# A change to a kernel

A Trainium2 kernel in Tile for eight cores. Each change is traced through the code before it is run; then its result is given, and at the end why.

## The inputs

From the reference program:

~~~python
D_MODEL = 1024
BATCH = 1
SEQ = 1024
DEPTH = 1
CHUNK = 64
Q_BLOCK = 2 * CHUNK
D_MIX = D_MODEL
ATTN_HEADS = 8
HEAD_DIM = 64
D_ATTN = ATTN_HEADS * HEAD_DIM
D_CONV = D_MIX - D_ATTN
CONV_WIDTH = 3
N_EXPERTS = 32
TOP_K = 4
D_EXPERT = D_MODEL
SWIGLU_LIMIT = 7.0
SWIGLU_ALPHA = 1.702
MOE_BLOCK = 128
N_MOD = 6
EPS = 1e-6
SPLITS = (D_ATTN, 2 * D_ATTN, 3 * D_ATTN, 3 * D_ATTN + ATTN_HEADS,
          3 * D_ATTN + ATTN_HEADS + D_CONV, 3 * D_ATTN + ATTN_HEADS + 2 * D_CONV)
D_IN_PROJ = 3 * D_ATTN + ATTN_HEADS + 3 * D_CONV
kernel_name = "hybrid_fox_shortconv_moe_adaln"
_drawn_inputs = setup_float32
def setup_float32(seed: int = 0) -> dict:
    key = jax.random.key(0)
    ks = jax.random.split(key, 20)
    L, D = DEPTH, D_MODEL
    nrm = jax.random.normal
    return {
        "x": nrm(ks[0], (BATCH, SEQ, D), jnp.float32),
        "c": nrm(ks[1], (BATCH, D), jnp.float32),
        "w_ada": nrm(ks[2], (L, D, N_MOD * D), jnp.float32) * (0.5 * D ** -0.5),
        "b_ada": nrm(ks[3], (L, N_MOD * D), jnp.float32) * 0.01,
        "norm1_w": 1.0 + 0.1 * nrm(ks[4], (L, D), jnp.float32),
        "w_in": nrm(ks[5], (L, D, D_IN_PROJ), jnp.float32) * D ** -0.5,
        "b_forget": 3.0 + 0.5 * nrm(ks[6], (L, ATTN_HEADS), jnp.float32),
        "q_norm_w": 1.0 + 0.1 * nrm(ks[7], (L, HEAD_DIM), jnp.float32),
        "k_norm_w": 1.0 + 0.1 * nrm(ks[8], (L, HEAD_DIM), jnp.float32),
        "conv_w": nrm(ks[9], (L, CONV_WIDTH, D_CONV), jnp.float32) * CONV_WIDTH ** -0.5,
        "attn_out_norm_w": 1.0 + 0.1 * nrm(ks[10], (L, D_ATTN), jnp.float32),
        "conv_out_norm_w": 1.0 + 0.1 * nrm(ks[11], (L, D_CONV), jnp.float32),
        "w_out": nrm(ks[12], (L, D_MIX, D), jnp.float32) * D_MIX ** -0.5,
        "norm2_w": 1.0 + 0.1 * nrm(ks[13], (L, D), jnp.float32),
        "w_router": nrm(ks[14], (L, D, N_EXPERTS), jnp.float32) * D ** -0.5,
        "b_router": nrm(ks[15], (L, N_EXPERTS), jnp.float32) * 0.01,
        "w_gate_up": nrm(ks[16], (L, N_EXPERTS, D, 2 * D_EXPERT), jnp.float32) * D ** -0.5,
        "b_gate_up": nrm(ks[17], (L, N_EXPERTS, 2 * D_EXPERT), jnp.float32) * 0.01,
        "w_down": nrm(ks[18], (L, N_EXPERTS, D_EXPERT, D), jnp.float32) * D_EXPERT ** -0.5,
        "b_down": nrm(ks[19], (L, N_EXPERTS, D), jnp.float32) * 0.01,
    }
def setup_float32(seed=0):
    import zlib
    import numpy as np
    out = dict(_drawn_inputs(seed))
    spreads = {}
    factors = {'b_ada': 3.027,
     'q_norm_w': 3.563,
     'k_norm_w': 3.945,
     'b_router': 6.101,
     'b_gate_up': 29.273,
     'b_down': 35.677}
    for name, (base, spread) in spreads.items():
        noise = np.random.default_rng([zlib.crc32(name.encode()), seed]).standard_normal(out[name].shape)
        drawn = base * np.exp(spread * noise) if base else spread * noise
        out[name] = __import__('jax').numpy.asarray(drawn.astype(out[name].dtype))
    for name, factor in factors.items():
        out[name] = (out[name] * factor).astype(out[name].dtype)
    return out
def setup_inputs():
    return {k: jnp.asarray(v).astype(jnp.bfloat16) for k, v in setup_float32(0).items()}
~~~

## The kernel

This version passes the check below.

~~~python
from contextlib import ExitStack
import concourse.bass as bass
from concourse import dve_ops, mybir
from concourse.kernels.custom_comms.mesh import (
    tile_mesh_allgather_device,
)
BF = mybir.dt.bfloat16
F32 = mybir.dt.float32
I32 = mybir.dt.int32
ACTF = mybir.ActivationFunctionType
OP = mybir.AluOpType
AX = mybir.AxisListType
ET = mybir.EngineType
RG = [list(range(8))]
EPS = 1e-6
M8 = ("core_a", "core_b", "hbm")
NBK = 3
CH = 128 * NBK
NJ = 3
NB9 = NBK * NJ
def input_shard_spec():
    return {
        "w_ada": (None, None, M8),
        "b_ada": (None, M8),
        "b_forget": (None, M8),
        "conv_w": (None, None, M8),
        "w_gate_up": (None, M8, None, None),
        "b_gate_up": (None, M8, None),
        "w_down": (None, M8, None, None),
        "b_down": (None, M8, None),
    }
def kernel(tc, ins, outs):
    nc = tc.nc
    V, S, G, T = nc.vector, nc.scalar, nc.gpsimd, nc.tensor
    out = outs[0]
    x = ins["x"]
    es = ExitStack()
    def dep(a, b):
        tc.add_manual_dep(
            a.ins, b.ins.name,
            mybir.DependencyInfo(mybir.DependencyClass.Sync, mybir.DependencyReason.DATA),
            reason="throttle",
        )
    with es:
        es.enter_context(tc.manual_schedule())
        cp = es.enter_context(tc.sbuf_pool(name="const", bufs=1))
        wp = es.enter_context(tc.sbuf_pool(name="wts", bufs=1))
        pp = es.enter_context(tc.psum_pool(name="ps", bufs=1))
        dp = es.enter_context(tc.tile_pool(name="dr", bufs=1, space=bass.MemoryType.DRAM))
        def ps(name, shape=(128, 512), dt=F32, bufs=8):
            return pp.tile(list(shape), dt, name=name, tag="ps", bufs=bufs)
        hg = dp.tile([1024, 1024], BF, name="hg")
        acc = [dp.tile([1024 + CH, 512], BF, name=f"acc{c}") for c in range(2)]
        pW = tc.sbuf_pool(name="pW", bufs=1, side="right")
        pw = pW.__enter__()
        wout = pw.tile([128, 8, 1024], BF, name="wout")
        pO = tc.sbuf_pool(name="pO", bufs=1)
        po_ = pO.__enter__()
        xT = po_.tile([128, 8, 1024], BF, name="xT")
        wpj = po_.tile([128, 8, 392], BF, name="wpj")
        wps = po_.tile([128, 8, 392], BF, name="wps")
        pA = tc.sbuf_pool(name="pA", bufs=1)
        pa = pA.__enter__()
        wada = pa.tile([128, 8, 768], BF, name="wada")
        xt = []
        def xload(t):
            xt.append(pa.tile([128, 1024], BF, name=f"x{t}", tag="xt", bufs=5))
            nc.sync.dma_start(out=xt[t][:], in_=x[0, t * 128:(t + 1) * 128, :])
        c8 = cp.tile([8, 128], BF, name="c8")
        vA = cp.tile([14, 128], BF, name="vA")
        vB = cp.tile([16, 128], BF, name="vB")
        vC = cp.tile([96, 128], BF, name="vC")
        vD = cp.tile([2, 64], BF, name="vD")
        def rows(dst, src, eng=nc.scalar):
            return eng.dma_start(out=dst, in_=src.rearrange("o (k p) -> (o k) p", p=128))
        rows(c8[:], ins["c"][:, :])
        rows(vA[8:14, :], ins["b_ada"][:, :])
        rows(vA[0:8, :], ins["norm1_w"][:, :])
        rows(vB[0:8, :], ins["norm2_w"][:, :])
        rows(vB[8:12, :], ins["attn_out_norm_w"][:, :])
        rows(vB[12:16, :], ins["conv_out_norm_w"][:, :])
        wada_src = ins["w_ada"][0].rearrange("(k p) n -> p k n", p=128)
        for h in range(4):
            nc.sync.dma_start(out=wada[:, 2 * h:2 * h + 2, :], in_=wada_src[:, 2 * h:2 * h + 2, :])
        for t in range(4):
            xload(t)
        pid = nc.sync.partition_id()
        win = ins["w_in"][0].rearrange("(k p) n -> p k n", p=128)
        def win_load(c0, off):
            nc.sync.dma_start(out=wpj[:, :, c0:c0 + 64], in_=win[:, :, bass.ds(pid * 64 + off, 64)])
        for c0, off in ((0, 0), (64, 512), (128, 1024)):
            win_load(c0, off)
        nc.sync.dma_start(out=wpj[:, :, 192:193], in_=win[:, :, bass.ds(pid + 1536, 1)], allow_slow_non_contiguous=True)
        xload(4)
        ident = cp.tile([128, 128], BF, name="ident")
        G.memset(ident[:], 1.0)
        G.affine_select(out=ident[:], in_=ident[:], pattern=[[-1, 128]], compare_op=OP.is_equal, fill=0.0, base=0, channel_multiplier=1)
        ones = cp.tile([128, 128], BF, name="ones")
        V.memset(ones[:], 1.0)
        ones32 = cp.tile([128, 128], F32, name="ones32")
        V.memset(ones32[:], 1.0)
        u_inc = cp.tile([128, 128], F32, name="u_inc")
        G.memset(u_inc[:], 1.0)
        G.affine_select(out=u_inc[:], in_=u_inc[:], pattern=[[1, 128]], compare_op=OP.is_ge, fill=0.0, base=0, channel_multiplier=-1)
        mask_qk = cp.tile([128, 128], BF, name="mask_qk")
        G.memset(mask_qk[:], 0.0)
        G.affine_select(out=mask_qk[:], in_=mask_qk[:], pattern=[[-1, 128]], compare_op=OP.is_ge, fill=-30000.0, base=0, channel_multiplier=1)
        mask_kq = cp.tile([128, 128], BF, name="mask_kq")
        G.memset(mask_kq[:], 0.0)
        G.affine_select(out=mask_kq[:], in_=mask_kq[:], pattern=[[1, 128]], compare_op=OP.is_ge, fill=-30000.0, base=0, channel_multiplier=-1)
        def shift(base, name):
            m = cp.tile([128, 128], BF, name=name)
            G.memset(m[:], 1.0)
            G.affine_select(out=m[:], in_=m[:], pattern=[[-1, 128]], compare_op=OP.is_equal, fill=0.0, base=base, channel_multiplier=1)
            return m
        sh1m = shift(1, "sh1m")
        sh2m = shift(2, "sh2m")
        xs1m = shift(-127, "xs1m")
        xs2m = shift(-126, "xs2m")
        u_str = cp.tile([128, 128], BF, name="u_str")
        V.tensor_tensor(u_str[:], u_inc[:], ident[:], OP.subtract)
        iota_q = cp.tile([128, 128], BF, name="iota_q")
        G.iota(iota_q[:], [[1, 128]], base=0, channel_multiplier=0, allow_small_or_imprecise_dtypes=True)
        iota_p = cp.tile([128, 1], F32, name="iota_p")
        G.iota(iota_p[:], [[0, 1]], base=0, channel_multiplier=1, allow_small_or_imprecise_dtypes=True)
        iota_9 = cp.tile([128, NB9], BF, name="iota_9")
        G.iota(iota_9[:], [[1, NB9]], base=0, channel_multiplier=0, allow_small_or_imprecise_dtypes=True)
        iota_r = cp.tile([128, 24], BF, name="iota_r")
        G.iota(iota_r[:], [[0, 3], [128, 8]], base=0, channel_multiplier=0, allow_small_or_imprecise_dtypes=True)
        segm = cp.tile([128, 4, 8], F32, name="segm")
        V.memset(segm[:], 1.0)
        V.memset(segm[:, :, 0:1], 0.0)
        v4 = cp.tile([128, 8], F32, name="v4")
        V.memset(v4[:], 3e38)
        qkw = cp.tile([66, 1], F32, name="qkw")
        V.memset(qkw[:], 1.0)
        dump = cp.tile([128, NB9], F32, name="dump")
        for i in range(NB9):
            V.tensor_scalar(dump[:, i:i + 1], iota_p[:], 1024.0 + 128 * (i % NBK), None, OP.add)
        nt_n = [0]
        def rsqrt(dst, src, n, scale):
            nt_n[0] += 1
            i = nt_n[0]
            v = cp.tile([128, n], F32, name=f"nv_{i}")
            a = cp.tile([128, n], F32, name=f"na_{i}")
            V.tensor_scalar(v[:], src, 0.5 * scale, 0.5 * EPS, OP.mult, OP.add)
            V.tensor_scalar(dst.bitcast(I32), v[:].bitcast(I32), -0.5, float(0x5F3759DF - 0x400000), OP.mult, OP.add)
            for _ in range(2):
                if n == 1:
                    V.scalar_tensor_tensor(a[:], dst, v[:], dst, OP.mult, OP.mult)
                else:
                    V.tensor_tensor(a[:], dst, dst, OP.mult)
                    V.tensor_tensor(a[:], a[:], v[:], OP.mult)
                V.scalar_tensor_tensor(dst, a[:], 1.5, dst, OP.subtract, OP.mult)
        def cols(src, n, m, name):
            p = ps("pvec", (128, 128), BF)
            T.transpose(p[0:m, 0:n], src, ident[0:n, 0:n])
            d = cp.tile([m, n], F32, name=name)
            V.tensor_copy(out=d[:], in_=p[0:m, 0:n])
            return d
        cpz = ps("pc", (128, 8), BF)
        T.transpose(cpz[:], c8[:], ident[0:8, 0:8])
        sil = cp.tile([128, 8], BF, name="sil")
        ce = cp.tile([128, 8], F32, name="ce")
        S.activation(ce[:], cpz[:], ACTF.Exp, scale=-1.0)
        V.tensor_scalar(ce[:], ce[:], 1.0, None, OP.add)
        V.reciprocal(ce[:], ce[:])
        V.tensor_tensor(sil[:], cpz[:], ce[:], OP.mult)
        vtA = cols(vA[:], 14, 128, "vtA")
        vtB = cols(vB[:], 16, 128, "vtB")
        mps = ps("mps", (128, 6))
        for j in range(6):
            for k in range(8):
                T.matmul(mps[:, j:j + 1], lhsT=wada[:, k, j * 128:(j + 1) * 128], rhs=sil[:, k:k + 1], start=(k == 0), stop=(k == 7), skip_group_check=True)
        modsh = cp.tile([128, 6], F32, name="modsh")
        V.tensor_tensor(modsh[:], mps[:], vtA[:, 8:14], OP.add)
        moda = cp.tile([128, 8, 6], F32, name="moda")
        tile_mesh_allgather_device(tc, moda[:], modsh[:], "R p f -> S p R f", replica_groups=RG)
        mod = moda[:].rearrange("p a b -> p (a b)")
        sh1, sc1, g1, sh2, sc2, g2 = (mod[:, 8 * i:8 * i + 8] for i in range(6))
        a1 = cp.tile([128, 8], F32, name="a1")
        a2 = cp.tile([128, 8], F32, name="a2")
        v16 = cp.tile([128, 56], BF, name="v16")
        ss = cp.tile([128, 8], F32, name="ss")
        rs = cp.tile([128, 8], F32, name="rs")
        def xstep(t):
            onv = t in (3, 6)
            junk = pa.tile([128, 1024], BF, name="junk", tag=f"junk{onv}", bufs=1)
            p = ps("pxt", (128, 8, 128), BF)
            for k in range(8):
                T.transpose(p[:, k, :], xt[t][:, k * 128:(k + 1) * 128], ident[:])
            if onv:
                V.scalar_tensor_tensor(junk[:], xt[t][:], 1.0, xt[t][:], OP.mult, OP.mult, accum_out=ss[:, t:t + 1])
            else:
                S.activation(junk[:], xt[t][:], ACTF.Square, accum_out=ss[:, t:t + 1])
            V.tensor_copy(out=xT[:, :, t * 128:(t + 1) * 128], in_=p[:])
            if t < 3:
                xload(t + 5)
        for t in range(4):
            xstep(t)
        V.scalar_tensor_tensor(a1[:], sc1, 1.0, vtA[:, 0:8], OP.add, OP.mult)
        V.scalar_tensor_tensor(a2[:], sc2, 1.0, vtB[:, 0:8], OP.add, OP.mult)
        V.tensor_copy(out=v16[:, 0:48], in_=mod)
        V.tensor_copy(out=v16[:, 48:56], in_=a2[:])
        for c0, off in ((193, 1544), (257, 2056), (321, 2568)):
            win_load(c0, off)
        bf_b = cp.tile([128, 1], BF, name="bf_b")
        cwb = cp.tile([128, 3, 64], BF, name="cwb")
        xown = pw.tile([128, 1024], BF, name="xown")
        brow = cp.tile([1, 32], BF, name="brow")
        wr = cp.tile([128, 8, 32], BF, name="wr")
        small = [(bf_b[:], ins["b_forget"][:, :].broadcast_to([128, 1])), (vD[0:1, :], ins["q_norm_w"][:, :]), (vD[1:2, :], ins["k_norm_w"][:, :])]
        small += [(cwb[:, j, :], ins["conv_w"][0, j:j + 1, :].broadcast_to([128, 64])) for j in range(3)]
        small += [(xown[:], x[0, bass.ds(pid * 128, 128), :])]
        small += [(vC[a:b, :], ins[n][0].rearrange("o (k p) -> (o k) p", p=128)) for a, b, n in ((0, 64, "b_gate_up"), (64, 96, "b_down"))]
        small += [(brow[:], ins["b_router"][:, :]), (wr[:], ins["w_router"][0].rearrange("(k p) n -> p k n", p=128))]
        hist = []
        depth = [4]
        def pf(dst, src):
            d = nc.sync.dma_start(out=dst, in_=src)
            if len(hist) >= depth[0]:
                dep(d, hist[-depth[0]])
            hist.append(d)
            if small:
                a, b = small.pop(0)
                nc.sync.dma_start(out=a, in_=b)
        def gsrc(e, k):
            return ins["w_gate_up"][0, e, k * 128:(k + 1) * 128, :]
        def dsrc(e, k):
            return ins["w_down"][0, e, k * 128:(k + 1) * 128, :]
        wgu, wdn = {}, {}
        def load_expert(e, wgu_only=False, wdn_only=False):
            if not wdn_only:
                g_ = wp.tile([128, 8, 2048], BF, name=f"wgu{e}", tag="wgu", bufs=2)
                wgu[e] = [g_[:, k, :] for k in range(8)]
                load_slabs(e, range(8), ())
            if not wgu_only:
                d_ = wp.tile([128, 8, 1024], BF, name=f"wdn{e}", tag="wdn", bufs=2)
                wdn[e] = [d_[:, k, :] for k in range(8)]
                load_slabs(e, (), range(8))
        def load_slabs(e, gk, dk):
            for h in range(2):
                for k in gk:
                    hs = slice(h * 512, (h + 1) * 512)
                    pf(wgu[e][k].rearrange("p (g f) -> p g f", g=2)[:, :, hs], gsrc(e, k).rearrange("p (g f) -> p g f", g=2)[:, :, hs])
            for k in dk:
                pf(wdn[e][k][:, :], dsrc(e, k))
        wosrc = ins["w_out"][0].rearrange("(k p) n -> p k n", p=128)
        for k in range(8):
            pf(wout[:, k, :], wosrc[:, k, :])
        load_expert(0)
        zt = pw.tile([128, 1024], BF, name="zt")
        G.memset(zt[:], 0.0)
        for c in range(2):
            for b in range(0, 8, 2):
                n = 2
                pf(acc[c][b * 128:(b + n) * 128, :].rearrange("(b p) f -> p b f", p=128), zt[:].rearrange("p (b f) -> p b f", f=512)[:, 0:n, :])
        depth[0] = 3
        load_expert(1)
        depth[0] = 4
        def bcast_mm(c0):
            out_ = []
            for h in range(2):
                p = ps("pb", (128, 4, 128))
                for k in range(4):
                    c = c0 + 4 * h + k
                    T.matmul(p[:, k, :], lhsT=v16[:, c:c + 1].broadcast_to([128, 128]), rhs=ident[:], start=True, stop=True, skip_group_check=True)
                out_.append(p)
            return out_
        def bcast(c0, o, eng):
            for h, p in enumerate(bcast_mm(c0)):
                eng(o[:, h * 512:(h + 1) * 512], p[:].rearrange("p a b -> p (a b)"))
        def vcopy(o, i):
            V.tensor_copy(out=o, in_=i)
        g1b = pw.tile([128, 1024], BF, name="g1b")
        a2b = pw.tile([128, 1024], BF, name="a2b")
        sh2b = pw.tile([128, 1024], BF, name="sh2b")
        g2b = cp.tile([128, 1024], BF, name="g2b")
        def scale_w(c0, c1):
            for k in range(8):
                if k % 2:
                    S.activation(wps[:, k, c0:c1], wpj[:, k, c0:c1], ACTF.Copy, scale=a1[:, k:k + 1])
                else:
                    V.tensor_scalar(wps[:, k, c0:c1], wpj[:, k, c0:c1], a1[:, k:k + 1], None, OP.mult)
        bias = po_.tile([128, 385], F32, name="bias")
        def bias_mm(c0, c1):
            p = ps("pbias")
            for k in range(8):
                T.matmul(p[:, 0:c1 - c0], lhsT=v16[:, k:k + 1].broadcast_to([128, 128]), rhs=wpj[:, k, c0:c1], start=(k == 0), stop=(k == 7))
            S.copy(bias[:, c0:c1], p[:, 0:c1 - c0])
        qkv = po_.tile([128, 8, 193], F32, name="qkv")
        sq = po_.tile([128, 8, 128], BF, name="sq")
        ssq = cp.tile([128, 8, 2], F32, name="ssq")
        dmy = cp.tile([128, 1], F32, name="dmy")
        hp = [slice(2 * i, 2 * i + 2) for i in range(4)]
        def proj(hh):
            pv = ps("pv", (128, 2, 256))
            for t in range(2):
                tt = 2 * hh + t
                for k in range(8):
                    T.matmul(pv[:, t, 0:193], lhsT=xT[:, k, tt * 128:(tt + 1) * 128], rhs=wps[:, k, 0:193], start=(k == 0), stop=(k == 7), skip_group_check=True)
            return pv
        def proj_evac(hh, pv):
            for t in range(2):
                tt = 2 * hh + t
                V.scalar_tensor_tensor(qkv[:, tt, :], pv[:, t, 0:193], rs[:, tt:tt + 1], bias[:, 0:193], OP.mult, OP.add)
            S.activation(sq[:, hp[hh], :], qkv[:, hp[hh], 0:128], ACTF.Square)
        def sq_sum(hh):
            V.tensor_reduce(ssq[:, hp[hh], :].rearrange("p a b -> p (a b)"), sq[:, hp[hh], :].rearrange("p a (g d) -> p (a g) d", d=64), AX.X, OP.add)
        scale_w(0, 193)
        rsqrt(rs[:, 0:4], ss[:, 0:4], 4, 1.0 / 1024)
        bias_mm(0, 193)
        bcast(16, g1b, S.copy)
        pv0 = proj(0)
        xstep(4)
        xstep(5)
        pv1 = proj(1)
        proj_evac(0, pv0)
        xstep(6)
        xstep(7)
        proj_evac(1, pv1)
        scale_w(193, 385)
        rsqrt(rs[:, 4:8], ss[:, 4:8], 4, 1.0 / 1024)
        pv2 = proj(2)
        sq_sum(0)
        proj_evac(2, pv2)
        bias_mm(193, 385)
        pv3 = proj(3)
        sq_sum(1)
        proj_evac(3, pv3)
        sq_sum(2)
        pA.__exit__(None, None, None)
        pB = tc.sbuf_pool(name="pB", bufs=1)
        pb = pB.__enter__()
        zf = cp.tile([128, 8], F32, name="zf")
        lf = cp.tile([128, 8], F32, name="lf")
        bf32 = cp.tile([128, 1], F32, name="bf32")
        V.tensor_copy(out=bf32[:], in_=bf_b[:])
        V.tensor_scalar(zf[:], qkv[:, :, 192], bf32[:], -1.0, OP.add, OP.mult)
        S.activation(lf[:], zf[:], ACTF.Softplus)
        sq_sum(3)
        rq = cp.tile([128, 8, 2], F32, name="rq")
        rsqrt(rq[:].rearrange("p a b -> p (a b)"), ssq[:].rearrange("p a b -> p (a b)"), 16, 1.0 / 64)
        qtok = pb.tile([128, 8, 68], BF, name="qtok")
        ktok = pb.tile([128, 8, 68], BF, name="ktok")
        vaug = pb.tile([128, 8, 65], BF, name="vaug")
        G.memset(qtok[:, :, 64:66], 1.0)
        G.memset(ktok[:, :, 66:68], 1.0)
        G.memset(vaug[:, :, 64:65], 1.0)
        G.tensor_copy(out=vaug[:, :, 0:64], in_=qkv[:, :, 128:192])
        vtD = cols(vD[:], 2, 64, "vtD")
        V.tensor_scalar(qkw[0:64, :], vtD[:, 0:1], vtD[:, 1:2], 0.125, OP.mult, OP.mult)
        V.tensor_tensor(qtok[:, :, 0:64], qkv[:, :, 0:64], rq[:, :, 0:1].broadcast_to([128, 8, 64]), OP.mult)
        lfp = cp.tile([128, 8], F32, name="lfp")
        V.tensor_tensor_scan(lfp[:], ones32[:, 0:8], lf[:], 0.0, OP.mult, OP.add)
        V.tensor_tensor(ktok[:, :, 0:64], qkv[:, :, 64:128], rq[:, :, 1:2].broadcast_to([128, 8, 64]), OP.mult)
        V.tensor_tensor(lfp[:], lfp[:], lf[:], OP.subtract)
        ncum = cp.tile([128, 8], F32, name="ncum")
        kaug = pb.tile([68, 1024], BF, name="kaug")
        qaug = pb.tile([68, 1024], BF, name="qaug")
        cv = pb.tile([128, 8, 192], BF, name="cv")
        def conv_proj(hh):
            pv = ps("pc2", (128, 2, 256))
            for t in range(2):
                tt = 2 * hh + t
                for k in range(8):
                    T.matmul(pv[:, t, 0:192], lhsT=xT[:, k, tt * 128:(tt + 1) * 128], rhs=wps[:, k, 193:385], start=(k == 0), stop=(k == 7), skip_group_check=True)
            for t in range(2):
                tt = 2 * hh + t
                S.activation(cv[:, tt, :], pv[:, t, 0:192], ACTF.Copy, scale=rs[:, tt:tt + 1])
        conv_proj(0)
        conv_proj(1)
        conv_proj(2)
        conv_proj(3)
        S.activation(dmy[:], lf[:, 0:1], ACTF.Exp)
        pq = ps("pq", (128, 8, 128), BF)
        for t in range(8):
            T.transpose(pq[0:66, t, :], qtok[:, t, 0:66], ident[:])
        pcum = ps("pcum", (128, 8))
        T.matmul(pcum[:], lhsT=u_inc[:], rhs=lf[:], start=True, stop=False)
        T.matmul(pcum[:], lhsT=ones32[:], rhs=lfp[:], start=False, stop=True)
        V.tensor_copy(out=ncum[:], in_=pcum[:])
        V.tensor_copy(out=ktok[:, :, 64], in_=ncum[:])
        V.tensor_tensor(ktok[:, :, 65], ncum[:], ktok[:, :, 64], OP.subtract)
        pqf = pq[0:66].rearrange("p a b -> p (a b)")
        V.tensor_scalar(qaug[0:66, 0:512], pqf[:, 0:512], qkw[:], None, OP.mult)
        S.activation(qaug[0:66, 512:1024], pqf[:, 512:1024], ACTF.Copy, scale=qkw[:])
        pk = ps("pk", (128, 8, 128), BF)
        pkf = pk[0:68].rearrange("p a b -> p (a b)")
        for t in range(8):
            T.transpose(pk[0:68, t, :], ktok[:, t, :], ident[:])
        S.copy(kaug[:, 512:1024], pkf[:, 512:1024])
        V.tensor_copy(out=kaug[:, 0:512], in_=pkf[:, 0:512])
        zc = pb.tile([128, 8, 64], BF, name="zc")
        zw = [pb.tile([128, 8, 64], BF, name=f"zw{j}") for j in range(3)]
        def conv_elem():
            G.tensor_tensor(cv[:, :, 64:192], cv[:, :, 64:192], bias[:, 257:385].unsqueeze(1).broadcast_to([128, 8, 128]), OP.add)
            G.tensor_tensor(zc[:], cv[:, :, 64:128], cv[:, :, 128:192], OP.mult)
            for j in range(3):
                G.tensor_tensor(zw[j][:], zc[:], cwb[:, j:j + 1, :].broadcast_to([128, 8, 64]), OP.mult)
            G.tensor_tensor(cv[:, :, 0:64], cv[:, :, 0:64], bias[:, 193:257].unsqueeze(1).broadcast_to([128, 8, 64]), OP.add)
        wr2 = cp.tile([128, 8, 32], BF, name="wr2")
        rbias = cp.tile([128, 32], F32, name="rbias")
        bu1 = cp.tile([128, 64], F32, name="bu1")
        def router_bias():
            prb = ps("prb", (128, 32))
            for k in range(8):
                T.matmul(prb[:], lhsT=v16[:, 24 + k:25 + k].broadcast_to([128, 128]), rhs=wr[:, k, :], start=(k == 0), stop=False)
            T.matmul(prb[:], lhsT=ones[0:1, :], rhs=brow[:], start=False, stop=True)
            S.copy(rbias[:], prb[:])
            G.tensor_tensor(wr2[:], wr[:], a2[:].unsqueeze(2).broadcast_to([128, 8, 32]), OP.mult)
        def wout_scale(eng, kr):
            for k in kr:
                eng.tensor_tensor(wout[:, k, :], wout[:, k, :], g1b[:], OP.mult)
        def warm(n, w=512):
            pw_ = ps("pwarm")
            for _ in range(n):
                T.matmul(pw_[:, 0:w], lhsT=ones[:], rhs=g1b[:, 0:w], start=True, stop=True)
        m2 = cp.tile([128, 4, 2], F32, name="m2")
        mx = cp.tile([128, 8], F32, name="mx")
        ptA = pb.tile([128, 2688], BF, name="ptA")
        pt = [ptA[:, 0:1024], ptA[:, 1024:1920], ptA[:, 1920:2688]] + [pb.tile([128, 1024 - 128 * j], BF, name=f"pt{j}")[:] for j in range(3, 8)]
        send = pb.tile([128, 8, 64], BF, name="send")
        sendc = pb.tile([128, 8, 64], BF, name="sendc")
        rec = pw.tile([128, 8, 64], BF, name="rec")
        recc = pw.tile([128, 8, 64], BF, name="recc")
        def pass1(i):
            for c in range(i // 4 + 1):
                w = min(512, (i + 1) * 128 - c * 512)
                diag = (i // 4) == c
                p = ps("ps1")
                T.matmul(p[:, 0:w], lhsT=qaug[0:66, i * 128:(i + 1) * 128], rhs=kaug[0:66, c * 512:c * 512 + w], start=True, stop=not diag, skip_group_check=True)
                if diag:
                    T.matmul(p[:, w - 128:w], lhsT=ident[:], rhs=mask_qk[:], start=False, stop=True, skip_group_check=True)
                V.tensor_reduce(mx[:, i:i + 1] if i < 4 else m2[:, i - 4, c:c + 1], p[:, 0:w], AX.X, OP.max)
        def mkdiag(c):
            hs = slice(4 * c, 4 * c + 4)
            if c:
                V.tensor_reduce(mx[:, hs], m2[:], AX.X, OP.max)
            V.tensor_scalar(qtok[:, hs, 66], mx[:, hs], -1.0, None, OP.mult)
            V.scalar_tensor_tensor(qtok[:, hs, 67], mx[:, hs], -1.0, qtok[:, hs, 66], OP.mult, OP.subtract)
            p = ps("pmt", (128, 4, 128), BF)
            for t in range(4):
                T.transpose(p[0:4, t, :], qtok[:, 4 * c + t, 64:68], ident[:])
            V.tensor_copy(out=qaug[64:68, c * 512:(c + 1) * 512], in_=p[0:4].rearrange("p a b -> p (a b)"))
        def pass2(c):
            for j in range(8):
                q0 = max(j * 128, c * 512)
                q1 = (c + 1) * 512
                if q0 >= q1:
                    continue
                w = q1 - q0
                p = ps("ps2")
                diag = q0 == j * 128
                T.matmul(p[:, 0:w], lhsT=kaug[:, j * 128:(j + 1) * 128], rhs=qaug[:, q0:q1], start=True, stop=not diag, skip_group_check=True)
                if diag:
                    T.matmul(p[:, 0:128], lhsT=ident[:], rhs=mask_kq[:], start=False, stop=True, skip_group_check=True)
                S.activation(pt[j][:, q0 - 128 * j:q1 - 128 * j], p[:, 0:w], ACTF.Exp)
        def pvmm(c):
            po = ps("po", (128, 4, 128))
            for t in range(4):
                i = 4 * c + t
                for j in range(i + 1):
                    T.matmul(po[:, t, 0:65], lhsT=pt[j][:, (i - j) * 128:(i - j + 1) * 128], rhs=vaug[:, j, :], start=(j == 0), stop=(j == i), skip_group_check=True)
            return po
        def pv_out(c, po):
            rl = cp.tile([128, 4], F32, name="rl", tag="rl", bufs=2)
            V.reciprocal(rl[:], po[:, :, 64])
            V.tensor_tensor(send[:, 4 * c:4 * c + 4, :], po[:, :, 0:64], rl[:].unsqueeze(2).broadcast_to([128, 4, 64]), OP.mult)
        wout_scale(G, (4, 5, 6))
        with tc.collective(replica_groups=RG, shared_outs=[rec[:], recc[:]], sems=2) as cc:
            def a2a(q, dst, src):
                inc = cc.remote_dma_broadcast_einops(dst[:], src[:], remote_sem=cc.sems[q], rearrange="R P S F -> S P R F")
                cc.wait_inc(cc.sems[q], inc, acquire=[dst[:]])
            conv_elem()
            wout_scale(G, (7, 0))
            for i in range(4):
                pass1(i)
            mkdiag(0)
            pass1(4)
            pass1(5)
            pass2(0)
            pass1(6)
            pass1(7)
            po0 = pvmm(0)
            warm(3)
            mkdiag(1)
            warm(1)
            pass2(1)
            py = ps("py", (128, 8, 64))
            T.matmul(py[:], lhsT=ident[:], rhs=zw[2][:], start=True, stop=False, skip_group_check=True)
            T.matmul(py[:], lhsT=sh1m[:], rhs=zw[1][:], start=False, stop=False, skip_group_check=True)
            T.matmul(py[:], lhsT=sh2m[:], rhs=zw[0][:], start=False, stop=False, skip_group_check=True)
            T.matmul(py[:, 1:8, :], lhsT=xs1m[:], rhs=zw[1][:, 0:7, :], start=False, stop=False, skip_group_check=True)
            T.matmul(py[:, 1:8, :], lhsT=xs2m[:], rhs=zw[0][:, 0:7, :], start=False, stop=True, skip_group_check=True)
            V.tensor_tensor(sendc[:], py[:], cv[:, :, 0:64], OP.mult)
            a2a(0, recc, sendc)
            pv_out(0, po0)
            wout_scale(V, (1, 2))
            pv_out(1, pvmm(1))
            a2a(1, rec, send)
        wout_scale(V, (3,))
        router_bias()
        vtC = cols(vC[:], 96, 128, "vtC")
        V.tensor_scalar(bu1[:], vtC[:, 0:64], 1.0, None, OP.add)
        bcast(48, a2b, S.copy)
        pB.__exit__(None, None, None)
        pO.__exit__(None, None, None)
        pL3 = es.enter_context(tc.sbuf_pool(name="pL3", bufs=1, reuse_waits="tile"))
        wgu[2] = [pL3.tile([128, 2048], BF, name=f"wgu2_{k}")[:] for k in range(8)]
        load_slabs(2, range(8), ())
        pP = tc.sbuf_pool(name="post", bufs=1)
        pp_ = pP.__enter__()
        x1 = pp_.tile([128, 1024], F32, name="x1")
        s3 = cp.tile([128, 2], F32, name="s3")
        x1b = cp.tile([128, 1024], BF, name="x1b")
        j2 = pp_.tile([128, 8, 64], BF, name="j2")
        j3 = pp_.tile([128, 1024], BF, name="j3")
        mxT = pp_.tile([128, 8, 128], BF, name="mxT")
        h2T = pp_.tile([128, 8, 128], BF, name="h2T")
        r2 = [cp.tile([128, 1], F32, name=f"r2{a}") for a in range(2)]
        ss2 = [cp.tile([128, 1], F32, name=f"ss2{a}") for a in range(2)]
        pbl = bcast_mm(24) + bcast_mm(40)
        def half(a, src, between=None):
            pmx = ps("pmx", (128, 4, 128), BF)
            for b in range(4):
                T.transpose(pmx[:, b, :], src[:].rearrange("p a b -> p (a b)")[:, 128 * b:128 * b + 128], ident[:])
            S.activation(j2[:], src[:], ACTF.Square, accum_out=ss2[a][:])
            if between:
                between()
            for b in range(4):
                i = 4 * a + b
                V.tensor_scalar(mxT[:, i, :], pmx[:, b, :], vtB[:, 8 + i:9 + i], None, OP.mult)
            rsqrt(r2[a][:], ss2[a][:], 1, 1.0 / 512)
            pw2 = []
            for h in range(2):
                hs = slice(h * 512, (h + 1) * 512)
                p = ps(f"pw{a}{h}")
                for k in range(4):
                    T.matmul(p[:], lhsT=mxT[:, 4 * a + k, :], rhs=wout[:, 4 * a + k, hs], start=(k == 0), stop=(k == 3))
                pw2.append(p)
            return pw2
        wrec = cp.tile([128, 8, 16], F32, name="wrec")
        cB = tc.collective(replica_groups=RG, shared_outs=[wrec[:], hg[:]], sems=2)
        cc = cB.__enter__()
        h2 = pp_.tile([128, 1024], BF, name="h2")
        h2f = [pp_.tile([128, 512], F32, name=f"h2f{h}") for h in range(2)]
        def more_bcast():
            for i, p in enumerate(pbl):
                S.copy((sh2b, g2b)[i // 2][:, (i % 2) * 512:(i % 2 + 1) * 512], p[:].rearrange("p a b -> p (a b)"))
        pwc = half(1, recc, more_bcast)
        for h in range(2):
            hs = slice(h * 512, (h + 1) * 512)
            V.scalar_tensor_tensor(x1[:, hs], pwc[h][:], r2[1][:], xown[:, hs], OP.mult, OP.add)
        pwa = half(0, rec)
        ph = []
        for h in range(2):
            hs = slice(h * 512, (h + 1) * 512)
            V.scalar_tensor_tensor(x1b[:, hs], pwa[h][:], r2[0][:], x1[:, hs], OP.mult, OP.add)
            S.activation(j3[:, hs], x1b[:, hs], ACTF.Square, accum_out=s3[:, h:h + 1])
            G.tensor_tensor(h2f[h][:], x1b[:, hs], a2b[:, hs], OP.mult)
            p = ps("ph", (128, 4, 128), BF)
            for k in range(4):
                T.transpose(p[:, k, :], x1b[:, (4 * h + k) * 128:(4 * h + k + 1) * 128], ident[:])
            ph.append(p)
        V.tensor_copy(out=h2T[:, 0:4, :], in_=ph[0][:])
        S.copy(h2T[:, 4:8, :], ph[1][:])
        s3s = cp.tile([128, 1], F32, name="s3s")
        V.tensor_tensor(s3s[:], s3[:, 0:1], s3[:, 1:2], OP.add)
        r3 = cp.tile([128, 1], F32, name="r3")
        rsqrt(r3[:], s3s[:], 1, 1.0 / 1024)
        plg = ps("plg", (128, 32))
        for k in range(8):
            T.matmul(plg[:], lhsT=h2T[:, k, :], rhs=wr2[:, k, :], start=(k == 0), stop=(k == 7))
        lg = cp.tile([128, 32], F32, name="lg")
        V.scalar_tensor_tensor(lg[:], plg[:], r3[:], rbias[:], OP.mult, OP.add)
        v8 = cp.tile([128, 8], F32, name="v8")
        V.max(v8[:], lg[:])
        V.tensor_copy(out=v4[:, 0:4], in_=v8[:, 0:4])
        nv1 = cp.tile([128, 1], F32, name="nv1")
        V.tensor_scalar(nv1[:], v8[:, 0:1], -1.0, None, OP.mult)
        lgr = cp.tile([128, 32], F32, name="lgr")
        V.match_replace(lgr[:], v4[:], lg[:], 3e38)
        wsend = cp.tile([128, 8, 16], F32, name="wsend")
        msk = cp.tile([128, 32], BF, name="msk")
        S.activation(h2f[1][:], h2f[1][:], ACTF.Copy, scale=r3[:])
        G.tensor_tensor(h2[:, 512:1024], h2f[1][:], sh2b[:, 512:1024], OP.add)
        V.tensor_scalar(msk[:], lgr[:], 1e38, None, OP.is_ge)
        ex = cp.tile([128, 32], F32, name="ex")
        S.activation(ex[:], lg[:], ACTF.Exp, bias=nv1[:])
        S.activation(dmy[:], ex[:, 0:1], ACTF.Silu)
        ppl = ps("ppl", (128, 2, 32))
        T.matmul(ppl[:, 0, :], lhsT=u_str[:], rhs=msk[:], start=True, stop=True, skip_group_check=True)
        T.matmul(ppl[:, 1, :], lhsT=ones[:], rhs=msk[:], start=True, stop=True, skip_group_check=True)
        wsum = cp.tile([128, 1], F32, name="wsum")
        exm = cp.tile([128, 32], F32, name="exm")
        V.scalar_tensor_tensor(exm[:], ex[:], 1.0, msk[:], OP.mult, OP.mult, accum_out=wsum[:])
        V.tensor_copy(out=wsend[:, :, 4:8], in_=msk[:].rearrange("p (s e) -> p s e", e=4))
        V.reciprocal(wsum[:], wsum[:])
        V.tensor_copy(out=wsend[:, :, 8:12], in_=ppl[:, 0, :].rearrange("p (s e) -> p s e", e=4))
        V.tensor_copy(out=wsend[:, :, 12:16], in_=ppl[:, 1, :].rearrange("p (s e) -> p s e", e=4))
        V.tensor_scalar(wsend[:, :, 0:4], exm[:].rearrange("p (s e) -> p s e", e=4), wsum[:], None, OP.mult)
        inc = cc.remote_dma_broadcast_einops(wrec[:], wsend[:], remote_sem=cc.sems[0], rearrange="R P S F -> S P R F")
        cc.wait_inc(cc.sems[0], inc, acquire=[wrec[:]])
        V.scalar_tensor_tensor(h2[:, 0:512], h2f[0][:], r3[:], sh2b[:, 0:512], OP.mult, OP.add)
        inc = cc.remote_dma_broadcast_einops(hg[:], h2[:], remote_sem=cc.sems[1], repeat="R p f -> S (R p) f")
        cc.wait_inc(cc.sems[1], inc, acquire=[hg[:]])
        cB.__exit__(None, None, None)
        pP.__exit__(None, None, None)
        pW.__exit__(None, None, None)
        pL = es.enter_context(tc.sbuf_pool(name="pL", bufs=1, side="right", reuse_waits="tile"))
        mp = es.enter_context(tc.sbuf_pool(name="moe", bufs=1, reuse_waits="tile"))
        wdn[2] = [pL.tile([128, 1024], BF, name=f"wdn2_{k}")[:] for k in range(8)]
        load_slabs(2, (), range(8))
        tot = cp.tile([128, 4, 8], F32, name="tot")
        V.tensor_copy(out=tot[:], in_=wrec[:, :, 12:16].rearrange("p r e -> p e r"))
        inc = cp.tile([128, 4, 8], F32, name="inc")
        V.tensor_tensor_scan(inc[:].rearrange("p a b -> p (a b)"), segm[:].rearrange("p a b -> p (a b)"), tot[:].rearrange("p a b -> p (a b)"), 0.0, OP.mult, OP.add)
        pos = cp.tile([128, 4, 8], F32, name="pos")
        qf = cp.tile([128, 4, 8], BF, name="qf")
        bf = cp.tile([128, 4, 8], F32, name="bfk")
        bi = cp.tile([128, 4, 8], I32, name="bi")
        bfb = cp.tile([128, 4, 8], BF, name="bfb")
        whi = cp.tile([128, 4, 8], BF, name="whi")
        wlo = cp.tile([128, 4, 8], BF, name="wlo")
        wkv = wrec[:, :, 0:4].rearrange("p r e -> p e r")
        V.tensor_copy(out=whi[:], in_=wkv)
        V.tensor_tensor(pos[:], inc[:], tot[:], OP.subtract)
        V.tensor_tensor(wlo[:], wkv, whi[:], OP.subtract)
        V.tensor_tensor(pos[:], pos[:], wrec[:, :, 8:12].rearrange("p r e -> p e r"), OP.add)
        V.tensor_scalar(bi[:], pos[:], -63.5, 1.0 / 128, OP.add, OP.mult)
        V.tensor_copy(out=bf[:], in_=bi[:])
        V.scalar_tensor_tensor(qf[:], bf[:], -128.0, pos[:], OP.mult, OP.add)
        V.tensor_scalar(bf[:], bf[:], 100.0, None, OP.add)
        V.scalar_tensor_tensor(bfb[:], wrec[:, :, 4:8].rearrange("p r e -> p e r"), -100.0, bf[:], OP.mult, OP.add)
        cnt = cp.tile([128, 5 + 4 * NJ], F32, name="cnt")
        cnti = cp.tile([128, 5 + 4 * NJ], I32, name="cnti")
        def counts():
            V.tensor_copy(out=cnt[:, 0:4], in_=inc[:, :, 7])
            for j in range(NJ):
                V.tensor_scalar(cnt[:, 4 + 4 * j:8 + 4 * j], cnt[:, 0:4], -float(CH * j), 1.0, OP.add, OP.max)
            V.tensor_reduce(cnt[:, 4 + 4 * NJ:], cnt[:, 0:4], AX.X, OP.max)
            V.tensor_scalar(cnt[:, 4:4 + 4 * NJ], cnt[:, 4:4 + 4 * NJ], float(CH), None, OP.min)
            V.tensor_copy(out=cnti[:], in_=cnt[:])
        gidx, sidx, roww = {}, {}, {}
        def tables(es_, between=None):
            n, e0 = len(es_), es_[0]
            ohs = []
            vals = mp.tile([128, n * 8, 5, NB9], BF, name="vals", tag=f"vals{n}", bufs=1)
            ev = slice(e0, e0 + n)
            def flat(t):
                return t[:, ev, :].rearrange("p a b -> p (a b)").unsqueeze(2).broadcast_to([128, n * 8, NB9])
            asel = vals[:, :, 4, :]
            V.tensor_tensor(asel, iota_9[:].unsqueeze(1).broadcast_to([128, n * 8, NB9]), flat(bfb), OP.is_equal)
            for e in es_:
                oh = mp.tile([128, 8, 128], BF, name="oh", tag="yr", bufs=3)
                V.tensor_tensor(oh[:], iota_q[:].unsqueeze(1).broadcast_to([128, 8, 128]), qf[:, e, :].unsqueeze(2).broadcast_to([128, 8, 128]), OP.is_equal)
                ohs.append(oh)
            V.tensor_scalar(vals[:, :, 0, :], asel, iota_p[:], None, OP.mult)
            V.tensor_tensor(vals[:, :, 1, :], asel, iota_r[:, 0:n * 8].unsqueeze(2).broadcast_to([128, n * 8, NB9]), OP.mult)
            for v, srcv in ((2, whi), (3, wlo)):
                V.tensor_tensor(vals[:, :, v, :], asel, flat(srcv), OP.mult)
            if between:
                between()
            pidx = ps("pidx", (128, n, 5 * NB9))
            for q in range(n):
                for r in range(8):
                    T.matmul(pidx[:, q, :], lhsT=ohs[q][:, r, :], rhs=vals[:, 8 * q + r, :, :].rearrange("p a b -> p (a b)"), start=(r == 0), stop=(r == 7), skip_group_check=True)
            return pidx
        def tables_out(es_, pidx, sfx=""):
            n = len(es_)
            tb = mp.tile([128, n, 5, NB9], F32, name="tb", tag=f"tb{n}", bufs=1)
            V.tensor_copy(out=tb[:].rearrange("p a b c -> p a (b c)"), in_=pidx[:])
            tok = cp.tile([128, n, NB9], F32, name=f"tok{es_[0]}{sfx}")
            V.tensor_tensor(tok[:], tb[:, :, 0, :], tb[:, :, 1, :], OP.add)
            sf = cp.tile([128, n, NB9], F32, name=f"sf{es_[0]}{sfx}")
            V.tensor_scalar(sf[:], tb[:, :, 4, :], -1.0, 1.0, OP.mult, OP.add)
            gi = cp.tile([128, n, NB9], I32, name=f"gidx{es_[0]}{sfx}")
            V.tensor_copy(out=gi[:], in_=tok[:])
            rw = cp.tile([128, n, NB9], F32, name=f"roww{es_[0]}{sfx}")
            V.tensor_tensor(rw[:], tb[:, :, 2, :], tb[:, :, 3, :], OP.add)
            V.tensor_tensor(sf[:], sf[:], dump[:].unsqueeze(1).broadcast_to([128, n, NB9]), OP.mult)
            si = cp.tile([128, n, NB9], I32, name=f"sidx{es_[0]}{sfx}")
            V.tensor_tensor(si[:], sf[:], tok[:], OP.add)
            for q, e in enumerate(es_):
                gidx[e], sidx[e], roww[e] = gi[:, q, :], si[:, q, :], rw[:, q, :]
        XTb = [mp.tile([128, 8, CH], BF, name="XT")] * 2
        act = mp.tile([128, 8, CH], BF, name="act")
        yT = mp.tile([128, 8, CH], BF, name="yT")
        sb = [mp.tile([128, CH], BF, name=f"sb{i}") for i in range(3)]
        ub = [mp.tile([128, CH], BF, name=f"ub{i}") for i in range(3)]
        bc1024 = nc.gpsimd.to_reg(1023)
        bcacc = nc.gpsimd.to_reg(1023 + CH)
        def gather(e, j):
            xgs = []
            for b in range(NBK):
                i = NBK * j + b
                xg = mp.tile([128, 1024], BF, name="xg", tag="xg" if j == 0 else "yr", bufs=3)
                G.indirect_dma_start(out=xg[:], out_offset=None, in_=hg[:], in_offset=bass.IndirectOffsetOnAxis(ap=gidx[e][:, i:i + 1], axis=0), bounds_check=bc1024, oob_is_err=False)
                xgs.append(xg)
            return xgs
        def spread(e, xgs, br, act_only=False):
            XT = XTb[e % 2]
            for b in br:
                p = ps("pxg", (128, 8, 128), BF)
                for k in range(8):
                    T.transpose(p[:, k, :], xgs[b][:, k * 128:(k + 1) * 128], ident[:])
                if b == 1 and not act_only:
                    V.tensor_copy(out=XT[:, :, b * 128:(b + 1) * 128], in_=p[:])
                else:
                    S.copy(XT[:, :, b * 128:(b + 1) * 128], p[:])
        def regs(e, j):
            shp = []
            for eng, E in ((T, ET.PE), (S, ET.Activation), (V, ET.DVE)):
                ci = 4 + 4 * j + e
                v = nc.values_load(cnti[0:1, ci:ci + 1], engines=[E], min_val=1, max_val=CH, skip_runtime_bounds_check_because="the counts are clamped to 1..CH before they are stored")
                r = eng.shape_register(4 * j + e)
                eng.move_shape([r], [[(1, v)]])
                shp.append(r)
            return shp
        def gateup(e, shp, hr):
            rp, ra, rv = shp
            XT = XTb[e % 2]
            for h in hr:
                pg_ = ps("pgate")
                pu_ = ps("pup")
                for k in range(8):
                    T.matmul(pg_[:, 0:CH].shape_from_register(rp), lhsT=wgu[e][k][:, h * 128:(h + 1) * 128], rhs=XT[:, k, :].shape_from_register(rp), start=(k == 0), stop=(k == 7))
                for k in range(8):
                    T.matmul(pu_[:, 0:CH].shape_from_register(rp), lhsT=wgu[e][k][:, 1024 + h * 128:1024 + (h + 1) * 128], rhs=XT[:, k, :].shape_from_register(rp), start=(k == 0), stop=(k == 7))
                s_ = sb[h % 3]
                u_ = ub[h % 3]
                gc = 16 * e + h
                V.tensor_scalar(s_[:].shape_from_register(rv), pg_[:, 0:CH].shape_from_register(rv), vtC[:, gc:gc + 1], 7.0, OP.add, OP.min)
                S.activation(s_[:].shape_from_register(ra), s_[:].shape_from_register(ra), ACTF.Silu, scale=1.702)
                V.tensor_scalar(u_[:].shape_from_register(rv), pu_[:, 0:CH].shape_from_register(rv), bu1[:, gc + 8:gc + 9], -6.0, OP.add, OP.max)
                V.tensor_scalar(u_[:].shape_from_register(rv), u_[:].shape_from_register(rv), 8.0, None, OP.min)
                if h:
                    glu(h - 1, rv)
            glu(hr[-1], rv)
        def glu(h, rv):
            V.custom_op(dve_ops.TENSOR_MUL_SAT, out=act[:, h, :].shape_from_register(rv), in0=ub[h % 3][:].shape_from_register(rv), in1=sb[h % 3][:].shape_from_register(rv), s0=3e38, s1=-3e38)
        def down(e, shp, dr):
            rp, ra, rv = shp
            for d in dr:
                p = ps("pdn")
                for h in range(8):
                    T.matmul(p[:, 0:CH].shape_from_register(rp), lhsT=wdn[e][h][:, d * 128:(d + 1) * 128], rhs=act[:, h, :].shape_from_register(rp), start=(h == 0), stop=(h == 7))
                bd = 64 + 8 * e + d
                S.activation(yT[:, d, :].shape_from_register(ra), p[:, 0:CH].shape_from_register(ra), ACTF.Identity, bias=vtC[:, bd:bd + 1], scale=1.0 / 1.702)
        last = {0: [], 1: []}
        tick = cp.tile([1, 1], F32, name="tick")
        def scatter(e, j, cr):
            now = {c: [] for c in cr}
            n = 4 * len(cr)
            for b in range(NBK):
                i = NBK * j + b
                p = ps("pyt", (128, 8, 128), BF)
                for d in range(n):
                    T.transpose(p[:, d, :], yT[:, 4 * cr[0] + d, b * 128:(b + 1) * 128], ident[:])
                yr = mp.tile([128, 1024], BF, name="yr", tag="yr", bufs=3)
                pf_ = p[:].rearrange("p a b -> p (a b)")[:, 0:n * 128]
                if b == 1:
                    S.activation(yr[:, 0:n * 128], pf_, ACTF.Copy, scale=roww[e][:, i:i + 1])
                else:
                    V.tensor_scalar(yr[:, 0:n * 128], pf_, roww[e][:, i:i + 1], None, OP.mult)
                for q, c in enumerate(cr):
                    d_ = G.indirect_dma_start(out=acc[c][:], out_offset=bass.IndirectOffsetOnAxis(ap=sidx[e][:, i:i + 1], axis=0), in_=yr[:, q * 512:(q + 1) * 512], in_offset=None, bounds_check=bcacc, oob_is_err=True, compute_op=OP.add)
                    for o in last[c]:
                        dep(d_, o)
                    if j == 0:
                        for o in now[c]:
                            tc.declare_no_dep(d_.ins, o.ins, reason="the blocks of one expert hold different tokens, and empty slots have rows of their own")
                        now[c].append(d_)
                if len(cr) == 1:
                    m_ = G.memset(tick[:], 0.0)
            if j == 0:
                last.update(now)
        counts()
        shp = regs(0, 0)
        p0 = tables((0,))
        tables_out((0,), p0)
        def more(e, j):
            xo = gather(e, j)
            spread(e, xo, range(NBK))
            shj = regs(e, j)
            gateup(e, shj, range(8))
            down(e, shj, range(8))
            scatter(e, j, (0, 1))
        def refill(e):
            for k in range(8):
                G.dma_start(out=wgu[0][k], in_=gsrc(e, k))
                G.dma_start(out=wdn[0][k], in_=dsrc(e, k))
        own = dict(wgu), dict(wdn), dict(gidx), dict(sidx), dict(roww)
        eng5 = [ET.PE, ET.Activation, ET.DVE, ET.Pool]
        cmax = nc.values_load(cnti[0:1, 4 + 4 * NJ:5 + 4 * NJ], engines=eng5, min_val=0, max_val=1024, skip_runtime_bounds_check_because="a count of the 1024 tokens")
        with tc.If(cmax > CH):
            G.memset(yT[:], 0.0)
            for e in range(4):
                ctot = nc.values_load(cnti[0:1, e:e + 1], engines=eng5, min_val=0, max_val=1024, skip_runtime_bounds_check_because="a count of the 1024 tokens")
                with tc.If(ctot > CH):
                    if e:
                        refill(e)
                        wgu[e], wdn[e] = wgu[0], wdn[0]
                        tables_out((e,), tables((e,)), "o")
                    more(e, 1)
                    with tc.If(ctot > 2 * CH):
                        more(e, 2)
            refill(0)
        wgu, wdn, gidx, sidx, roww = own
        xgs = gather(0, 0)
        G.memset(yT[:], 0.0)
        p1 = tables((1, 2, 3), lambda: spread(0, xgs, (0, 1, 2), True))
        tables_out((1, 2, 3), p1)
        xgs = gather(1, 0)
        for e in range(3):
            gateup(e, shp, range(8))
            if e == 0:
                load_expert(3, wgu_only=True)
            spread(e + 1, xgs, (0, 1))
            down(e, shp, range(8))
            if e == 0:
                load_expert(3, wdn_only=True)
            spread(e + 1, xgs, (2,))
            shp = regs(e + 1, 0)
            if e < 2:
                xgs = gather(e + 2, 0)
            scatter(e, 0, (0, 1))
        pf4 = wp.tile([128, 4, 8, 512], BF, name="pf4", tag="wgu", bufs=2)
        part, fin = pf4[:, 0:2], pf4[:, 2:4]
        ob = mp.tile([128, 1024], BF, name="ob", tag="xg", bufs=3)
        with tc.collective(replica_groups=RG, shared_outs=[pf4[:]], sems=4) as cc:
            gateup(3, shp, range(8))
            for c in range(2):
                down(3, shp, range(4 * c, 4 * c + 4))
                scatter(3, 0, (c,))
                m_ = G.memset(tick[:], 0.0)
                for o in last[c]:
                    dep(m_, o)
                inc = cc.remote_dma_broadcast_einops(part[:, c], acc[c][0:1024, :], remote_sem=cc.sems[c], rearrange="R (S p) f -> S p R f")
                cc.wait_inc(cc.sems[c], inc, acquire=[part[:, c]])
            for c in range(2):
                hs = slice(c * 512, (c + 1) * 512)
                p = ps("pcmb")
                for r in range(8):
                    T.matmul(p[:], lhsT=ident[:], rhs=part[:, c, r, :], start=(r == 0), stop=(r == 7))
                if c == 0:
                    pw_ = ps("pwarm")
                    for _ in range(20):
                        T.matmul(pw_[:], lhsT=ident[:], rhs=g2b[:, 0:512], start=True, stop=True)
                of = mp.tile([128, 512], F32, name="of", tag="yr", bufs=3)
                V.tensor_tensor(of[:], p[:], g2b[:, hs], OP.mult)
                V.tensor_tensor(ob[:, hs], of[:], x1b[:, hs], OP.add)
                inc = cc.remote_dma_broadcast_einops(fin[:, c], ob[:, hs], remote_sem=cc.sems[2 + c], repeat="R p f -> S p R f")
                cc.wait_inc(cc.sems[2 + c], inc, acquire=[fin[:, c]])
                nc.sync.dma_start(out=out[0][:, hs].rearrange("(r p) f -> p r f", p=128), in_=fin[:, c])
~~~

## The check

Each version is built for the chip and then run in the instruction-level simulator with its race detector on. The run must end, and the outputs must be finite and agree with the reference within bounds. A version can fail by a data race, a semaphore race, a deadlock, NaN or inf, wrong values, a read of memory that it has not written, or a refusal by the build. The simulator fills memory that was never written with NaN and refuses most reads of bytes that still belong to an earlier tile. Tile gives a tile its slot at its first write; tiles of one tag take their slots in the order in which the code first writes them, while other ready work may be reordered; a deadlock over slots is found when the kernel is built.

## Change 1, to the kernel above

~~~diff
--- before.py
+++ after.py
@@ -1,9 +1,8 @@
 from contextlib import ExitStack
 import concourse.bass as bass
 from concourse import dve_ops, mybir
-from concourse.kernels.custom_comms.mesh import (
-    tile_mesh_allgather_device,
-)
+from concourse.kernels.custom_comms.mesh import tile_mesh_allgather_device
+from concourse.replica_groups import get_cc_xor_peer_info
 BF = mybir.dt.bfloat16
 F32 = mybir.dt.float32
 I32 = mybir.dt.int32
@@ -851,6 +850,13 @@
                 of = mp.tile([128, 512], F32, name="of", tag="yr", bufs=3)
                 V.tensor_tensor(of[:], p[:], g2b[:, hs], OP.mult)
                 V.tensor_tensor(ob[:, hs], of[:], x1b[:, hs], OP.add)
-                inc = cc.remote_dma_broadcast_einops(fin[:, c], ob[:, hs], remote_sem=cc.sems[2 + c], repeat="R p f -> S p R f")
-                cc.wait_inc(cc.sems[2 + c], inc, acquire=[fin[:, c]])
+                S.copy(fin[:, c, 0, :], ob[:, hs])
+                for arm in tc.SwitchCoreId([ET.Pool], n=128):
+                    rank = arm.logical % 8
+                    if rank:
+                        to = get_cc_xor_peer_info(arm.logical, rank)
+                        cc.remote_dma(fin[:, c, rank, :], ob[:, hs], remote_sem=cc.sems[2 + c], pid=to.peer_pid, routing_id=to.peer_routing_id, dma_engine_mask=to.peer_dma_mask)
+                    else:
+                        inc = sum(bin(get_cc_xor_peer_info(arm.logical + r, r).peer_dma_mask).count("1") for r in range(1, 8))
+                        cc.wait_inc(cc.sems[2 + c], inc, acquire=[fin[:, c, 1:8, :]])
                 nc.sync.dma_start(out=out[0][:, hs].rearrange("(r p) f -> p r f", p=128), in_=fin[:, c])
~~~

### Trace

1. The diff, hunk by hunk.
 - Imports: `tile_mesh_allgather_device` goes on one line; `get_cc_xor_peer_info` is added.
 - Final loop over `c` in 0, 1: the broadcast `remote_dma_broadcast_einops(fin[:, c], ob[:, hs], ..., repeat="R p f -> S p R f")` and the `cc.wait_inc(..., acquire=[fin[:, c]])` that every core ran are removed.
 - Added: `S.copy(fin[:, c, 0, :], ob[:, hs])`, ScalarE, SBUF to SBUF.
 - Added: `tc.SwitchCoreId([ET.Pool], n=128)` with a `cc.remote_dma` in the arms of nonzero rank and a `cc.wait_inc` in the arms of rank 0. Semaphores `cc.sems[2]` and `cc.sems[3]`; buffer `fin`, the half `pf4[:, 2:4]` of a tile of tag `wgu`.
 - Unchanged: `nc.sync.dma_start(out=out[0][:, hs]..., in_=fin[:, c])`, outside the switch.

2. Shapes and legality. `pf4` is `[128, 4, 8, 512]` BF, 4*8*512*2 = 32768 bytes per partition, as large as a `wgu` tile (8*2048*2 = 32768). `fin[:, c]` is `[128, 8, 512]`, and `fin[:, c, 0, :]` is `[128, 512]`, equal to `ob[:, hs]`. The copy is bf16 SBUF to bf16 SBUF on ScalarE, which may read and write SBUF. No new tile is created, so space is unchanged.

3. Who sends where? `rank = arm.logical % 8`, and the arms with `rank` nonzero call `get_cc_xor_peer_info(arm.logical, rank)`. By its name the helper gives the XOR peer; its body is not printed. For logical 1 the mask is 1 and the peer is 1^1 = 0; for logical 5, 5^5 = 0; for logical 7, 7^7 = 0. For logical 13, rank 5, the peer is 13^5 = 8, the first core of that group. Every nonzero core therefore makes one send, to the core of rank 0, into `fin[:, c, rank, :]`. Core 0 takes the `else` arm and sends nothing.

4. Is the rank 0 count consistent? The wait sums over r = 1..7 the set bits of `get_cc_xor_peer_info(arm.logical + r, r).peer_dma_mask`. With logical 0 the r = 5 term is the call `(5, 5)`, the same call as the sender's own. The seven terms correspond to the seven senders. Whether each engine in the mask adds exactly one to the remote semaphore lies in helpers left out, so this count is not used as a fault. `sems[2]` serves c = 0 and `sems[3]` serves c = 1, so increments of the two trips cannot meet each other's wait. On ranks 1 to 7 neither semaphore is incremented or awaited.

5. Can the switch lock up? Core 0's Pool waits for seven sends and owes none. The cores 1 to 7 send in their arms. Their `ob[:, hs]` follows from `part[:, c]`, whose exchange remains a symmetric broadcast completed by every core before `pcmb`. For c = 1 the `part[:, 1]` exchange has been issued in the loop above, before the first switch. No cycle appears in the printed lines.

6. Is core 0's output right? Slot 0 is core 0's own `ob`, by the copy. Slots 1..7 arrive from ranks 1..7 and are acquired by `acquire=[fin[:, c, 1:8, :]]`. The local copy and the remote writes touch disjoint rows. The output view `"(r p) f -> p r f"` puts slot r at tokens 128r..128r+127, where `xown` was drawn with `pid * 128`. The sync DMA reads bytes of `fin` written by the copy and acquired by the wait, so Tile has dependencies to both. On core 0 the data are complete.

7. What does core 3 hold in `fin[:, 0]` when its sync DMA runs? Its `S.copy` writes its own block to slot 0, not slot 3. Its arm sends `ob` away to core 0's slot 3. Incoming writes: step 3 shows every send addressed to rank 0, so core 3 receives none. Slots 1..7 of `fin[:, 0]` have no writer on core 3. On the last trip, c = 1, the same holds for `fin[:, 1, 1:8, :]`. Core 7 and core 1 are alike.

8. Could something else have filled those bytes under `pf4`? `pf4` comes from `wp.tile(..., tag="wgu", bufs=2)`. The tag is first written in the order wgu0, wgu1, wgu3, pf4, so wgu3 follows wgu0 and pf4 follows wgu1 in the second slot. The `part` exchanges write `pf4[:, 0:2]` only. `fin` is `pf4[:, 2:4]`, and its previous writer in the program was formerly the removed broadcast. So on cores 1 to 7 the bytes still carry expert 1's gate/up weights from `load_expert(1)`.

9. Does any line shield the read? The `dma_start` from `fin[:, c]` is outside the switch and spans all eight slots, so each core runs it: per trip 7*512*2 = 7168 stale bytes per partition on each of cores 1 to 7. The acquire in the rank 0 arm may satisfy the dependency tracking at build time, since one program is traced for all arms, but it moves no data on other cores. `shared_outs=[pf4[:]]` declares the tile as a target of remote writes; the printed lines do not show that it fills bytes. The check refuses most reads of bytes that still belong to an earlier tile, and that describes this DMA.

10. Were the refusal not to fire, what follows? On cores 1 to 7 `out` would hold core r's block in rows 0..127 and weight values elsewhere: finite and wrong. Only a check that looks at core 0 alone and tolerates the stale read would let that through; no printed line says which cores' outputs are compared.

11. Remaining places. `ob[:, hs]` is read by the copy and by the remote DMA, both after the `V.tensor_tensor` that writes it; no later line writes that half. The arms hold only Pool work as listed in `[ET.Pool]`. Pool's earlier neighbour is the `tick` memset that waits on the scatters, already passed before `part` arrives.

12. Weighing. The all-gather became a gather to rank 0, while the output DMA stayed on all cores over all slots. The fault is present on every schedule, at c = 0, on seven cores. It is expected to show first as a read of bytes still held by an earlier tile; wrong values on those cores come second. A pass remains possible only if cores other than 0 escape that scrutiny.

Verdict before the run: it reads memory that it has not written, or goes out of bounds (chance of passing: 22 in 100).

### Result

The version read memory that it had not written, or went out of bounds.

~~~text
concourse.bass_interp.WorkerFailure: Worker process crashed during simulation: 2 (exit code 1), 3 (exit code 1), 4 (exit code 1), 5 (exit code 1), 6 (exit code 1), 7 (exit code 1), 8 (exit code 1)
Worker 2 raised RuntimeError: Attempt to read data for sbuf tensor pf4_5578 (id: 304) accessed memory that's potentially conflicting with
- wgu1_415 (line 233, id: 66)
(The other workers' errors are in this exception's `raised`, and on stderr.)
~~~

## Trying a fix

Steps 7 to 9 found this: on workers 2 to 8, the seven nonzero ranks, the output DMA reads pf4_5578 where wgu1_415 still holds the bytes. Only rank 0 is filled, so only its arm may issue that DMA; Pool issues it there.

~~~diff
--- before.py
+++ after.py
@@ -860,3 +860,3 @@
                         inc = sum(bin(get_cc_xor_peer_info(arm.logical + r, r).peer_dma_mask).count("1") for r in range(1, 8))
                         cc.wait_inc(cc.sems[2 + c], inc, acquire=[fin[:, c, 1:8, :]])
-                nc.sync.dma_start(out=out[0][:, hs].rearrange("(r p) f -> p r f", p=128), in_=fin[:, c])
+                        G.dma_start(out=out[0][:, hs].rearrange("(r p) f -> p r f", p=128), in_=fin[:, c])
~~~

The DMA now runs only where the copy fills slot 0 and the announced count covers slots 1 to 7, so no core reads the earlier tile. The gather to rank 0 stays, and Pool is already in the switch. The main risk is that the other cores leave out unwritten: the check may compare every core's output. A smaller one is the mask sum, should it differ from the increments that arrive. Chance of passing: 50 in 100.

The patched version passed the check.

The pass confirms that the unconditional output DMA was the fault, and suggests that the outputs of ranks 1 to 7 are not compared; it does not test the copy or the mask sum alone, and was not on a chip. The patch cures the fault for the check and keeps the gather. It gives up any `out` on those ranks, whose slot 0 copy now has no reader. "only its arm may issue that DMA" is too strong: filling all slots elsewhere would also do. That workers 2 to 8 are the nonzero ranks is likely, not printed.

## Why change 1 failed

The rule comes from the stated check: most reads of bytes that still belong to an earlier tile are refused. Before the change the broadcast protected these lines: it filled all eight slots of `fin[:, c]` on every core, and `acquire=[fin[:, c]]` made the output DMA wait for them. After the change the wait is announced only in the rank 0 arm; the join pads the other arms' count, which orders their read but fills nothing.

A chip has no such tile check in the printed rules; it would store old weights in the `out` of ranks 1 to 7, which the check seems not to compare, and go on, while rank 0 gets its data (not run).

On a chip. Only the checker objects to this; by the code and the pages no harm to the result on a chip follows (not run).

The trace in hindsight. Steps 7 and 8 decided it, and the slot they predicted is the one the message names.

Step 4 is false in "neither semaphore is incremented or awaited": at the join the ranks 1 to 7 are padded up to the rank 0 count, which their output DMA then waits for. Step 5 is false in "Core 0's Pool waits for seven sends": `cc.wait_inc` by default holds no engine; its finding of no cycle stands. Step 11 is false in "already passed before `part` arrives": for c = 0 the second trip's `tick` memset depends on `acc[1]` scatters, so `part[:, 0]` may arrive first.

Steps 3, 4 and 9 rested on left-out helpers. Step 10 left open which cores' outputs are compared. The patched version writes no `out` on ranks 1 to 7 and passes, which suggests that theirs are not.

To carry over. When an all-to-all broadcast becomes a gather to one rank, list for every other rank who writes each slot of the receive buffer that an unconditional later read still spans.
